# A change to a kernel

A Trainium2 kernel in raw Bass. Each change is traced through the code before it is run; then its result is given, and at the end why.

## The inputs

From the reference program:

~~~python
D_MODEL = 1024
BATCH = 1
SEQ = 256
DEPTH = 1
NORM_EPS = 1e-5
GLA_HEADS = 4
GLA_DK = 128
GLA_DV = 256
GLA_GATE_RANK = 16
GLA_TAU = 16.0
GLA_CHUNK = 64
SWA_Q_HEADS = 16
SWA_KV_HEADS = 2
SWA_GROUP = SWA_Q_HEADS // SWA_KV_HEADS
SWA_HEAD_DIM = 64
SWA_WINDOW = 128
ROPE_THETA = 10000.0
N_EXPERTS = 32
TOP_K = 4
D_FF = D_MODEL
SWIGLU_LIMIT = 7.0
SWIGLU_ALPHA = 1.702
MOE_BLOCK = 256
SPLIT_SIZES = (
    GLA_HEADS * GLA_DK,
    GLA_HEADS * GLA_DK,
    GLA_HEADS * GLA_DV,
    GLA_HEADS * GLA_DV,
    GLA_GATE_RANK,
    SWA_Q_HEADS * SWA_HEAD_DIM,
    SWA_KV_HEADS * SWA_HEAD_DIM,
    SWA_KV_HEADS * SWA_HEAD_DIM,
    D_MODEL,
    D_MODEL,
)
D_IN = sum(SPLIT_SIZES)
kernel_name = "hybrid_gla_swa_sink_moe"
_drawn_inputs = setup_inputs
def setup_inputs(seed: int = 0) -> dict:
    key = jax.random.key(seed)
    ks = jax.random.split(key, 20)
    f32 = jnp.float32
    L = DEPTH
    def nrm(k, shape, scale):
        return jax.random.normal(k, shape, f32) * scale
    return {
        "x": nrm(ks[0], (BATCH, SEQ, D_MODEL), 1.0),
        "g_mix": 1.0 + nrm(ks[1], (L, D_MODEL), 0.02),
        "w_in": nrm(ks[2], (L, D_MODEL, D_IN), D_MODEL ** -0.5),
        "b_in": nrm(ks[3], (L, D_IN), 0.02),
        "w_gla_gate": nrm(ks[4], (L, GLA_GATE_RANK, GLA_HEADS * GLA_DK), GLA_GATE_RANK ** -0.5),
        "b_gla_gate": nrm(ks[5], (L, GLA_HEADS * GLA_DK), 0.5),
        "g_gla_head": 1.0 + nrm(ks[6], (L, GLA_DV), 0.02),
        "w_gla_out": nrm(ks[7], (L, GLA_HEADS * GLA_DV, D_MODEL), (GLA_HEADS * GLA_DV) ** -0.5),
        "sinks": nrm(ks[8], (L, SWA_Q_HEADS), 1.0),
        "w_swa_out": nrm(ks[9], (L, SWA_Q_HEADS * SWA_HEAD_DIM, D_MODEL), (SWA_Q_HEADS * SWA_HEAD_DIM) ** -0.5),
        "w_out": nrm(ks[10], (L, D_MODEL, D_MODEL), D_MODEL ** -0.5),
        "g_ffn": 1.0 + nrm(ks[11], (L, D_MODEL), 0.02),
        "w_router": nrm(ks[12], (L, D_MODEL, N_EXPERTS), D_MODEL ** -0.5),
        "b_router": nrm(ks[13], (L, N_EXPERTS), 0.01),
        "w_e1": nrm(ks[14], (L, N_EXPERTS, D_MODEL, 2 * D_FF), D_MODEL ** -0.5),
        "b_e1": nrm(ks[15], (L, N_EXPERTS, 2 * D_FF), 0.01),
        "w_e2": nrm(ks[16], (L, N_EXPERTS, D_FF, D_MODEL), D_FF ** -0.5),
        "b_e2": nrm(ks[17], (L, N_EXPERTS, D_MODEL), 0.01),
        "g_final": 1.0 + nrm(ks[18], (D_MODEL,), 0.02),
    }
def setup_inputs(seed=0):
    import zlib
    import numpy as np
    out = dict(_drawn_inputs(seed))
    spreads = {}
    factors = {'g_gla_head': 3.36, 'sinks': 3.502, 'b_e1': 8.0, 'b_e2': 8.0, 'g_final': 2.907}
    for name, (base, spread) in spreads.items():
        noise = np.random.default_rng([zlib.crc32(name.encode()), seed]).standard_normal(out[name].shape)
        drawn = base * np.exp(spread * noise) if base else spread * noise
        out[name] = __import__('jax').numpy.asarray(drawn.astype(out[name].dtype))
    for name, factor in factors.items():
        out[name] = (out[name] * factor).astype(out[name].dtype)
    return out
~~~

## The kernel

This version passes the check below. Parts that the changes do not touch are left out, as marked.

~~~python
from contextlib import ExitStack
import numpy as np
import concourse.bass as bass
from concourse import mybir
ALU = mybir.AluOpType
ACT = mybir.ActivationFunctionType
F32 = mybir.dt.float32
F32R = mybir.dt.float32r
BF16 = mybir.dt.bfloat16
U32 = mybir.dt.uint32
I32 = mybir.dt.int32
AX_X = mybir.AxisListType.X
P = 128
D = 1024
SEQ = 256
TT = SEQ // P
KT = D // P
EPS = 1e-5
GH, GDK, GDV = 4, 128, 256
# ... lines 20 to 22 left out
RANK = 16
QH, HD = 16, 64
# ... lines 25 to 27 left out
HG = 4
NGRP = QH // HG * TT
NEG = -1e30
NE = 32
TOPK = 4
SLOTS = 64
PASSES = SEQ // SLOTS
# ... lines 35 to 37 left out
BW = 512
# ... lines 39 to 56 left out
KH = KT // 2
# ... lines 58 to 61 left out
NPJ = 3
C_GMIX, C_BQ, C_BK, C_BGA, C_BGB, C_BGATE, C_GFFN, C_BLR = 0, 8, 12, 16, 24, 32, 36, 44
NCV = 45
R_SINK, R_HEAD, R_ROUTER = 0, 16, 272
NROW = 304
# ... lines 67 to 96 left out
def program(nc, x, wblk, wskv, wgate, cv, rows, brow, tab, wrout, be1, be2, gfin, wexp, out):
    with ExitStack() as ctx:
# ... lines 99 to 103 left out
        with ExitStack() as rounded:
            slots_R = [rounded.enter_context(nc.sbuf_tensor(f"slot{n}_R", [P, SLOTW], F32R)) for n in range(NSLOT)]
            HT_R, GV_R, GR_R = [
                rounded.enter_context(nc.sbuf_tensor(name + "_R", shapes[name], F32R)) for name in ("HT", "GV", "GR")]
            rounded.enter_context(nc.sbuf_tensor("not_rounded", [P, 3 * D], F32R))
            SQ_R, SQR_R = [
                rounded.enter_context(nc.sbuf_tensor(name + "_R", shapes[name], F32R)) for name in ("SQ", "SQR")]
# ... lines 111 to 114 left out
        GRX = sb("GRX", [P, 5 * D])
        GR = GRX[:, 0:2 * D].rearrange("p (i d) -> p i d", i=TT)
        EXT1 = GRX[:, D:5 * D]
        X = GRX[:, 2 * D:4 * D].rearrange("p (i d) -> p i d", i=TT)
# ... lines 119 to 122 left out
        SIG = sb("SIG", [P, D])
# ... lines 124 to 128 left out
        ROW = sb("ROW", [P, NROW])
        TAB = sb("TAB", [P, NTAB])
        WR = sb("WR", [P, KT, NE])
# ... lines 132 to 142 left out
        WG = in_tail(GH * GDK)
# ... lines 144 to 168 left out
        S_CNT, S_CMP, S_NP = small(152, 1), small(153, PASSES), small(157, 1)
# ... lines 170 to 175 left out
        HTL, HTL_R = (slot(HTL_SLOT, r).rearrange("p (k t) -> p k t", k=KT) for r in (False, True))
        qT = feature(SQ)
        HT2 = (HT_R[:], HTL_R)
# ... lines 179 to 217 left out
        PS = ctx.enter_context(nc.psum_tensor("PS", [P, 8, 512], F32))
        def bk(b, w=512, p=P):
            return PS[0:p, b, 0:w]
        x_in, ident_in, tab_in, cv_in, row_in = sem("x_in"), sem("ident_in"), sem("tab_in"), sem("cv_in"), sem("row_in")
        wg_in, wr_in, be1_in, be2_in, gfin_in = sem("wg_in"), sem("wr_in"), sem("be1_in"), sem("be2_in"), sem("gfin_in")
        unit_in = [sem(f"unit_in{q}") for q in range(len(W_SLOTS))]
        hi_ready = sem("hi_ready")
        lo_v, lo_p = sem("lo_v"), sem("lo_p")
        first_used = sem("first_used")
        bias_in = [sem(f"bias_in{q}") for q in range(2)]
        pj_full = [sem(f"pj_full{b}") for b in range(NPJ)]
        pj_free = [sem(f"pj_free{b}") for b in range(NPJ)]
        ssq0, var0, sd0 = sem("ssq0"), sem("var0"), sem("sd0")
        diag_ready, rsr_full, xt_full, ht_raw, ht_hi, ht_ready = (
            sem("diag_ready"), sem("rsr_full"), sem("xt_full"), sem("ht_raw"), sem("ht_hi"), sem("ht_ready"))
# ... lines 233 to 239 left out
        gr_sig, gr_ready, gr_last = sem("gr_sig"), sem("gr_ready"), sem("gr_last")
# ... lines 241 to 247 left out
        rsp_in, rsp_ready, rsb_full, grs_ready = sem("rsp_in"), sem("rsp_ready"), sem("rsb_full"), sem("grs_ready")
# ... lines 249 to 255 left out
        resid_done, cnt_read = sem("resid_done"), sem("cnt_read")
# ... lines 257 to 271 left out
        def w_unit(u, rounded=False):
            return slot(W_SLOTS[w_slot(u)], rounded)[:, 0:unit_width(u)]
        def h_unit(u, rounded=False):
            return slot(H_SLOTS[(u - (NU - len(H_SLOTS))) % len(H_SLOTS)], rounded)[:, 0:unit_width(u)]
        def unit_width(u):
            return KH * (SKVW if BLOCKS[u // 2] == "skv" else BW)
        def by_pool(u):
            return u % 2 == 1 or u == 18
        def split_done(eng, u):
            n = sum(by_pool(m) == by_pool(u) for m in range(u + 1))
            eng.wait_ge(lo_p if by_pool(u) else lo_v, n + by_pool(u))
            if u == 0:
                eng.wait_ge(lo_p, 1)
# ... lines 285 to 292 left out
        def multiplied(eng, u):
            if u % 2 == 0:
                eng.wait_ge(first_used, u // 2 + 1)
            elif BLOCKS[u // 2] == "skv":
                eng.wait_ge(lr_full, 1)
            else:
                eng.wait_ge(pj_full[u % NPJ], u // NPJ + 1)
# ... lines 300 to 302 left out
        def _(sp):
            for i in range(TT):
                sp.dma_start(X[:, i, :], x[i * P:(i + 1) * P, :]).then_inc((x_in, x_in1)[i], 16)
            def bias(n):
                sp.dma_start(BRW[:, n % 2, :], brow[n:n + 1, :].partition_broadcast(P)).then_inc(bias_in[n % 2], 16)
            def first_chunk(c):
                s, dst = slot_of(c)
                if c == 0:
                    sp.wait_ge(gla_o, GH)
                    sp.wait_ge(sw_out, NGRP)
                if EARLY <= c < NCHUNK:
                    for n in (2 * s, 2 * s + 1):
                        if n in W_SLOTS:
                            multiplied(sp, NU - len(W_SLOTS) + W_SLOTS.index(n))
                        elif n in H_SLOTS:
# ... lines 318 to 320 left out
            for u in range(NU):
                if u >= len(W_SLOTS):
                    multiplied(sp, u - len(W_SLOTS))
                if BLOCKS[u // 2] == "skv":
                    sp.dma_start(w_unit(u), wskv[u % 2]).then_inc(unit_in[w_slot(u)], 16)
                else:
                    sp.dma_start(w_unit(u), wblk[u - 2 * (u >= 6)]).then_inc(unit_in[w_slot(u)], 16)
# ... lines 328 to 366 left out
            for i in range(TT):
                sp.wait_ge(out_ready, i + 1)
                sp.dma_start(out[i * P:(i + 1) * P, BW:D], OUTB[:, i, BW:D]).then_inc(out_done, 16)
# ... lines 370 to 373 left out
        @block.gpsimd
        def _(pool):
            nc.gpsimd.memset(PTG[:], 0.0).then_inc(gla_zero, 1)
            pool.wait_ge(hi_ready, 1)
# ... lines 378 to 386 stand in the diff
                pool.wait_ge(gr_sig, u - 13)
                nc.gpsimd.tensor_tensor(part, part, SIG[:, m * BW:(m + 1) * BW], ALU.mult).then_inc(gr_half, 1)
                pool.wait_ge(gr_half, u - 13)
                pv = part.rearrange("p (h d) -> p h d", h=2)
                nc.gpsimd.tensor_tensor(pv, pv, ROW[:, R_HEAD:R_HEAD + GDV].unsqueeze(1).broadcast_to([P, 2, GDV]),
                                        ALU.mult).then_inc(gr_ready, 1)
            for u in range(NU):
                if u == 21:
                    gr_finish(16)
                if by_pool(u):
                    pool.wait_ge(hi_ready, u + 1)
                    quarter = unit_width(u) // 4
                    for n in range(4):
                        part = slice(n * quarter, (n + 1) * quarter)
# ... lines 401 to 406 stand in the diff
                    nc.gpsimd.tensor_copy(TRIB[:, 0, :], TAB[:, T_TRI:T_TRI + P]).then_inc(tri_ready, 1)
                    nc.gpsimd.memset(TRIB[:, 1, :], 1.0).then_inc(tri_ready, 1)
                if u in (19, 20):
                    gr_finish(u - 5)
# ... lines 411 to 414 left out
            for q in range(2 * TT):
# ... lines 416 to 419 left out
                nc.gpsimd.tensor_tensor(left, x_part, hi, ALU.subtract).then_inc(rest1, 1)
                pool.wait_ge(xp2, q + 1)
                nc.gpsimd.tensor_tensor(lo, left, mid, ALU.subtract).then_inc(xp3, 1)
            pool.wait_ge(chunk_used, HELD)
            pool.dma_start(GF, gfin.partition_broadcast(P)).then_inc(gfin_in, 16)
        @block.tensor
        def _(pe):
            mm = nc.tensor.matmul
# ... lines 428 to 430 left out
            for a in range(4):
# ... lines 432 to 435 left out
                if a == 1:
                    pe.wait_ge(diag_ready, TT)
                    for i in range(TT):
                        last = mm(PS[:, 3, i * P:(i + 1) * P], TAB[:, T_ONE:T_ONE + P], DIAG[:, i * P:(i + 1) * P],
# ... lines 440 to 448 left out
            def dense(i, hooks={}):
                name = BLOCKS[i]
                token = name in TOKEN_MAJOR
                src = {"gl": OA2, "sw": OB2, "wo": MIX2}.get(name[:2], HT2)
                w = KVW if name == "skv" else BW
                width = SKVW if name == "skv" else BW
                banks = []
                for kh in range(2):
                    u = 2 * i + kh
                    split_done(pe, u)
                    ws = (h_unit(u, True), w_unit(u, True))
                    if name[:2] == "wo":
                        pe.wait_ge(mix_lo, 2 * (kh + 1))
                    def chain(dst, left, right):
                        for k in range(KH):
                            for a, b in ((0, 0), (1, 0), (0, 1)):
                                last = mm(dst, left(k, a), right(k, b), start=(kh == 0 and k == 0 and a + b == 0 and first),
                                          stop=(kh == 1 and k == KH - 1 and b == 1), skip_group_check=True)
                        return last
                    for half in range(2):
                        if kh == 0:
                            banks.append(pj_bank())
                        b = banks[half]
                        first = True
                        if token:
                            last = chain(bk(b, w), lambda k, p: src[p][:, KH * kh + k, half * P:(half + 1) * P],
                                         lambda k, p: ws[p][:, k * width:k * width + w])
                        else:
                            for f in range(2):
                                first = f == 0
                                c = (2 * half + f) * P
                                last = chain(PS[:, b, f * SEQ:(f + 1) * SEQ], lambda k, p: ws[p][:, k * width + c:k * width + c + P],
                                             lambda k, p: src[p][:, KH * kh + k, :])
                        if kh == 1:
                            last.then_inc(pj_full[b], 1)
                        elif half == 1 and name != "skv":
                            last.then_inc(first_used, 1)
                        if half == 1 and name == "skv":
                            first = True
                            last = chain(PS[:, 3, 0:SEQ], lambda k, p: ws[p][:, k * width + KVW:(k + 1) * width],
                                         lambda k, p: src[p][:, KH * kh + k, :])
                            last.then_inc(lr_full if kh else first_used, 1)
                        for step in hooks.get((kh, half), ()):
                            step()
            def transpose16(get_src, full):
                for a in range(4):
                    for q in range(4):
                        k, i = 2 * a + q // 2, q % 2
                        last = nc.tensor.transpose(PS[:, 4 + a, q * P:(q + 1) * P], get_src(i, k), ident)
# ... lines 498 to 522 stand in the diff
            def gate_input():
                pe.wait_ge(lr_ready, 1)
                pe.wait_ge(wg_in, 16)
                for h in range(GH):
                    last = mm(PS[:, 6 + h // 2, (h % 2) * SEQ:(h % 2 + 1) * SEQ], WG[0:RANK, h * GDK:(h + 1) * GDK],
                              LRT[0:RANK, :], start=True, stop=True)
# ... lines 529 to 540 left out
            def scores(n):
                i, g4 = n // (NGRP // TT), n % (NGRP // TT)
# ... lines 543 to 549 left out
                for hh in range(HG):
                    h = HG * g4 + hh
                    p0 = (h % 2) * HD
                    last = mm(PS[:, 4 + hh % 2, (hh // 2) * SEQ:(hh // 2) * SEQ + ns],
# ... lines 554 to 556 left out
            def probs_t(n):
                i = n // (NGRP // TT)
# ... lines 559 to 567 left out
            def values(n):
                i, g4 = n // (NGRP // TT), n % (NGRP // TT)
# ... lines 570 to 574 left out
                for hh in range(HG):
                    for st in range(i + 1):
                        last = mm(PS[:, 3, hh * HD:(hh + 1) * HD], PTS[:, n % 2, hh, st * P:(st + 1) * P],
                                  KVRAW[:, st, P + kv * HD:P + (kv + 1) * HD], start=(st == 0), stop=(st == i))
                last.then_inc(sw_o, 1)
            def swa_slot(n):
                def run(n=n):
                    if 0 <= n - 2 < NGRP:
                        values(n - 2)
                    if 0 <= n - 1 < NGRP:
                        probs_t(n - 1)
                    if n < NGRP:
# ... lines 587 to 593 left out
            def attention_t():
                pe.wait_ge(sw_out, NGRP)
# ... lines 596 to 638 left out
            def new_x_t(n):
                for i in range(TT):
                    evacuated(pe, 2 * (NB - 2 + n) + i)
                    for k in range(KH * n, KH * (n + 1)):
# ... lines 643 to 646 left out
            def logits(n):
                if n == 0:
                    pe.wait_ge(xnT_ready, 2)
                for k in range(KH * n, KH * (n + 1)):
                    if k % 2 == 0:
                        pe.wait_ge(xnT_ready, k // 2 + 1)
                    for i in range(TT):
                        last = mm(PS[:, 4 + i, 0:NE], xnT[:, k, i * P:(i + 1) * P], WR[:, k, :],
                                  start=(k == 0), stop=(k == KT - 1))
                return last
            pe.wait_ge(wr_in, 16)
            dense(NB - 1, {(0, 1): [lambda: new_x_t(0)], (1, 0): [lambda: logits(0)]})
            def residual(i, n):
                return mm(bk(2 * i + n), ident, X[:, i, n * BW:(n + 1) * BW], start=True, stop=True, skip_group_check=True)
# ... lines 661 to 669 left out
            mm(PS[:, 4, 0:NE], tri, MK[:, 0, :], start=True, stop=True)
            mm(PS[:, 4, NE:2 * NE], tri, MK[:, 1, :], start=True, stop=False)
            mm(PS[:, 4, NE:2 * NE], ones, MK[:, 0, :], start=False, stop=True)
            mm(PS[:, 4, 2 * NE:3 * NE], ones, MK[:, 0, :], start=True, stop=False)
            mm(PS[:, 4, 2 * NE:3 * NE], ones, MK[:, 1, :], start=False, stop=True).then_inc(rank_full, 1)
            def gather_scale():
                for n in range(3 * TT):
                    last = mm(PS[:, 5, SEQ:SEQ + SLOTS], RSP[:, n % TT, n // TT, :], SEL[:, n % TT, :],
                              start=(n == 0), stop=(n == 3 * TT - 1))
                last.then_inc(rsb_full, 1)
            def gather():
                for k in range(KT):
                    for n in range(3 * TT):
                        last = mm(PS[:, 7, k * SLOTS:(k + 1) * SLOTS], XP[n // TT][:, n % TT, k * P:(k + 1) * P],
                                  SEL[:, n % TT, :], start=(n == 0), stop=(n == 3 * TT - 1))
                last.then_inc(xg_full, 1)
            def scatter(i):
                for n in range(2):
                    rows = slice(n * SLOTS, (n + 1) * SLOTS)
                    last = mm(bk(2 * i + n), SELT[rows, i * P:(i + 1) * P], Y[rows, :],
                              start=False, stop=True, skip_group_check=True)
                return last
            def both_halves(b, lhsT, rhs, start, stop):
                for g in range(2):
                    last = mm(PS[g * SLOTS:(g + 1) * SLOTS, b, :], lhsT, rhs[:, g * 512:(g + 1) * 512],
# ... lines 695 to 698 left out
            gather_scale()
            pe.wait_ge(xp2, 2 * TT)
            pe.wait_ge(xp3, 2 * TT)
            gather()
            pe.wait_ge(be1_ready, 1)
            pe.wait_ge(be2_ready, 1)
            pe.wait_ge(cnt_read, 1)
            def expert(turn, j):
                e = turn * UNROLL + j
                first = isinstance(turn, int)
                def chunk(c):
                    n = j * CH + c
                    s, data = slot_of(n) if first and n < NCHUNK else refill(n)
                    if first and n < NCHUNK:
                        pe.wait_ge(slot_in[s], 16)
                    elif first and n < HELD:
# ... lines 715 to 722 left out
                for n in range(2):
                    both_halves(4 + n, SELE, BE1[:, n * D:(n + 1) * D], True, False)
                pe.wait_ge(xt_ready, e + 1)
                for c in range(CH1):
                    w = chunk(c)
                    for kk in range(2):
                        k = 2 * c + kk
                        for n in range(2):
                            last = both_halves(4 + n, XT[:, k, :], w[:, (2 * kk + n) * D:(2 * kk + n + 1) * D],
                                               False, k == KT - 1)
                    if c == 0:
                        pe.wait_ge(y_ready, e + 1)
                        for g in range(2):
                            last = mm(PS[g * SLOTS:(g + 1) * SLOTS, 6, :], SELE, BE2[:, g, :], start=True, stop=False)
# ... lines 737 to 752 left out
                for c in range(CH2):
                    w = chunk(CH1 + c)
                    for kk in range(4):
                        f = 4 * c + kk
                        o = (2 * (f % 4) + f // 4) * SLOTS
                        last = both_halves(6, AT[:, o:o + SLOTS], w[:, kk * D:(kk + 1) * D],
# ... lines 759 to 774 left out
        def _(act):
            fn = nc.scalar.activation
            steps = [0]
            def link(ins):
                steps[0] += 1
                ins.then_inc(act_step, 1)
                act.wait_ge(act_step, steps[0])
            def split(u):
# ... lines 783 to 785 left out
                fn(h_unit(u, True), w_unit(u), ACT.Copy).then_inc(hi_ready, 1)
# ... lines 787 to 800 left out
            for a in range(4):
                act.wait_ge(ht_raw, 2 * (a + 1))
                fn(HT_R[:, 2 * a:2 * a + 2, :], HTL[:, 2 * a:2 * a + 2, :], ACT.Copy).then_inc(ht_hi, 1)
# ... lines 804 to 809 left out
            fn(LRT[0:RANK, :], PS[0:RANK, 3, 0:SEQ], ACT.Identity, bias=col(C_BLR, p=RANK)).then_inc(lr_ready, 1)
            def feature_major(i, dst, c, func):
                for half in range(2):
                    u = 2 * i + half
                    act.wait_ge(pj_full[u % NPJ], u // NPJ + 1)
# ... lines 815 to 848 left out
            def gr_sigmoid(u):
# ... lines 850 to 853 left out
                fn(SIG[:, m * BW:(m + 1) * BW], GR[:, m, n * BW:(n + 1) * BW], ACT.Sigmoid).then_inc(gr_sig, 1)
# ... lines 855 to 886 left out
            act.wait_ge(gr_last, 1)
# ... lines 888 to 942 left out
            fn(RSP, S_RP[:, :, 0:3].unsqueeze(3).broadcast_to([P, TT, 3, P]), ACT.Copy).then_inc(rsp_ready, 1)
# ... lines 944 to 948 left out
            with act.Fori(0, passes) as b:
                with act.Fori(0, NE) as e:
# ... lines 951 to 954 left out
                    fn(AT, bk(4), ACT.Copy).then_inc(at_ready, 1)
                    act.wait_ge(selT_full, done + 1)
                    act.wait_ge(scattered, done + 1)
                    act.wait_ge(grs_ready, done + 2)
                    fn(SELT[0:SLOTS, :], PS[0:SLOTS, 5, 0:SEQ], ACT.Copy).then_inc(selT_a, 1)
                    act.wait_ge(chunk_used, done * CH + CH)
                    fn(Y, bk(6), ACT.Copy).then_inc(y_ready, 1)
            preload(ACT.Sqrt)
            def squares(i):
                act.wait_ge(moe_done, i + 1)
                for n in range(2):
                    fn(OUTB[:, i, n * BW:(n + 1) * BW], bk(2 * i + n), ACT.Square,
# ... lines 967 to 983 left out
        def _(dve):
            v = nc.vector
            steps = [0]
            def link(ins):
                steps[0] += 1
                ins.then_inc(dve_step, 1)
                dve.wait_ge(dve_step, steps[0])
# ... lines 991 to 993 left out
            def rest(u):
                dve.wait_ge(hi_ready, u + 1)
                v.tensor_tensor(w_unit(u, True), w_unit(u), h_unit(u, True).bitcast(F32), ALU.subtract).then_inc(lo_v, 1)
            mean_eps(S_SS, S_VAR, D, ssq0, TT, var0)
# ... lines 998 to 1004 left out
            link(v.tensor_copy(RSR, PS[:, 3, 0:SEQ]))
            for a in range(4):
                dve.wait_ge(xt_full, a + 1)
# ... lines 1008 to 1023 stand in the diff
                if part == 2:
                    v.tensor_copy(places[0], raw).then_inc(done, 1)
                else:
                    link(v.tensor_copy(places[0], raw))
                    link(v.tensor_copy(places[2 - part], places[0]))
                    link(v.tensor_tensor(raw, raw, places[0], ALU.subtract))
# ... lines 1030 to 1032 left out
            def biases2(part):
                dve.wait_ge(be2_in, 16)
                bias_part(part, BE2, BE2R, 1, be2_ready)
            def token_major(u, dst, w, done=None):
# ... lines 1037 to 1039 left out
                dve.wait_ge(pj_full[u % NPJ], u // NPJ + 1)
                v.tensor_tensor(dst, bk(u % NPJ, w), BRW[:, n % 2, 0:w], ALU.add).then_inc(pj_free[u % NPJ], 1)
            cos = TAB[:, T_COS:T_COS + TT * HALF].rearrange("p (i d) -> p i d", i=TT)
            sin = TAB[:, T_SIN:T_SIN + TT * HALF].rearrange("p (i d) -> p i d", i=TT)
            def rotate(src, dst, n, i, done):
                t1 = SIG[:, 0:n * HALF].rearrange("p (h d) -> p h d", h=n)
                t2 = SIG[:, BW:BW + n * HALF].rearrange("p (h d) -> p h d", h=n)
                c = cos[:, i, :].unsqueeze(1).broadcast_to([P, n, HALF])
                s = sin[:, i, :].unsqueeze(1).broadcast_to([P, n, HALF])
                v.tensor_tensor(t1, src[:, :, 0, :], c, ALU.mult)
                link(v.tensor_tensor(t2, src[:, :, 1, :], s, ALU.mult))
                for d in dst:
                    last = v.tensor_tensor(d[:, :, 0, :], t1, t2, ALU.subtract)
# ... lines 1053 to 1065 left out
            for u in range(6):
# ... lines 1067 to 1073 left out
                if 0 < u < 4:
                    rest(2 * u + 2)
            rotate_queries(1)
            def decay_sums():
                dve.wait_ge(gate_sp, 1)
                link(v.scalar_tensor_tensor(W2, TMP, 0.0, W1, ALU.min, ALU.subtract))
# ... lines 1080 to 1082 left out
            def block_exponents():
                bh = B.rearrange("p (h t) -> p h t", h=GH)
                v.tensor_tensor(W0.rearrange("p (h t) -> p h t", h=GH)[:, :, 0:P],
                                bh[:, :, P - 1:P].broadcast_to([P, GH, P]), bh[:, :, 0:P], ALU.subtract).then_inc(decay_in, 1)
                for w, half in ((W1, 64), (W2, 32)):
                    n = GH * SEQ // (2 * half)
                    wv = w.rearrange("p (n s t) -> p n s t", s=2, t=half)
                    bv = B.rearrange("p (n s t) -> p n s t", s=2, t=half)
                    ref = bv[:, :, 0, half - 1:half].broadcast_to([P, n, half])
                    v.tensor_tensor(wv[:, :, 0, :], ref, bv[:, :, 0, :], ALU.subtract)
                    v.tensor_tensor(wv[:, :, 1, :], bv[:, :, 1, :], ref, ALU.subtract).then_inc(decay_in, 1)
# ... lines 1094 to 1098 left out
            def decay_products(level):
# ... lines 1100 to 1106 left out
                elif level < 3:
                    w, half = ((W1, 64), (W2, 32))[level - 1]
                    dve.wait_ge(decay_out, level + 1)
                    a, q, k = (t.rearrange("p (n s t) -> p n s t", s=2, t=half) for t in (w, GQT, GKT))
# ... lines 1111 to 1124 left out
            rest(10)
            decay_sums()
            rest(12)
            dve.wait_ge(kt_full, 1)
            v.tensor_copy(KTT[:].rearrange("p g t -> p (g t)"), bk(3)).then_inc(kt_ready, 1)
# ... lines 1130 to 1133 left out
            def swa_mask(n):
                i, g4 = n // (NGRP // TT), n % (NGRP // TT)
                q, ns = n % 2, (i + 1) * P
                dve.wait_ge(sw_s, n + 1)
                m = (mask[:, P:SEQ] if i == 0 else mask).unsqueeze(1).broadcast_to([P, 2, ns])
# ... lines 1139 to 1144 left out
                link(v.tensor_reduce(S_MX[q], SS[:, q, :, 0:ns], AX_X, ALU.max))
                sink = ROW[:, R_SINK + HG * g4:R_SINK + HG * (g4 + 1)]
                link(v.tensor_tensor(S_MX[q], S_MX[q], sink, ALU.max))
                v.tensor_scalar(S_NM[q], S_MX[q], -1.0, None, ALU.mult)
                v.tensor_tensor(S_DS[q], sink, S_MX[q], ALU.subtract).then_inc(sw_max, 1)
            def swa_pt(n):
                i = n // (NGRP // TT)
# ... lines 1152 to 1154 left out
            def swa_out(n):
                i, g4 = n // (NGRP // TT), n % (NGRP // TT)
# ... lines 1157 to 1160 left out
                link(v.tensor_tensor(S_DEN[q], S_SUM[q], S_ES[q], ALU.add))
                link(v.reciprocal(S_RD[q], S_DEN[q]))
                dve.wait_ge(sw_o, n + 1)
                v.tensor_tensor(SQR[:, i, g4 * HG * HD:(g4 + 1) * HG * HD].rearrange("p (a b d) -> p b a d", a=2, b=2),
# ... lines 1165 to 1170 stand in the diff
                u = 10 + n
                evac = u % 2 == 1 and u < 18
                if evac:
                    dst, c = (GV, (u - 10) // 2 * BW) if u < 14 else (GR, (u - 14) // 2 * BW)
# ... lines 1175 to 1180 stand in the diff
                    swa_pt(n - 1)
                if n < NGRP:
                    swa_mask(n)
                if evac:
                    token_major(u, dst[:, 1, c:c + BW], BW)
                if not by_pool(n + 13):
                    rest(n + 13)
                if n == 0:
                    block_exponents()
                elif n == 1:
# ... lines 1191 to 1193 left out
            def rest_t(pair, full, done):
                dve.wait_ge(full, 4)
                for a in range(4):
                    hi = pair[0][:, 2 * a:2 * a + 2, :].bitcast(F32)
                    if done is obt_lo:
                        dve.wait_ge(obt_hi, a + 1)
                    else:
# ... lines 1201 to 1212 stand in the diff
            dve.wait_ge(gla_sc, 1)
            sc = PS[:, 4:8, :]
            v.tensor_copy(PTG[:, :, 0, :], sc[:, :, 0:P])
            tiles = sc[:, :, P:P + SEQ].rearrange("p h (i c) -> p h i c", i=TT)
# ... lines 1217 to 1220 left out
            for q in range(4):
                s = slice(32 * q, 32 * q + 32)
                last = v.tensor_tensor(PTG[s, :, 1:3, 32 * q:32 * q + 32], tiles[s, :, :, 96:128],
                                       TAB[s, T_DIAG:T_DIAG + 32].unsqueeze(1).unsqueeze(1).broadcast_to([32, GH, TT, 32]), ALU.mult)
            last.then_inc(gla_pt, 1)
            mean_eps(S_GS, S_GVAR, GDV, gla_sq, GH * TT, gla_var)
# ... lines 1227 to 1229 left out
            dve.wait_ge(gr_last, 1)
            for h in range(GH):
                for i in range(TT):
                    g = GR[:, i, h * GDV:(h + 1) * GDV]
                    n = TT * h + i
                    v.scalar_tensor_tensor(g, PS[:, 4 + h, i * GDV:(i + 1) * GDV], S_GRS[:, n:n + 1], g,
                                           ALU.mult, ALU.mult).then_inc(gla_oa, 1)
            rest(26)
            rest(28)
            rest_t(OA2, oat_full, oat_lo)
            biases1(0)
            rest(30)
            for i in (13, 14):
                for half in range(2):
                    u, c = 2 * i + half, 2 * (i - 13) + half
# ... lines 1245 to 1254 stand in the diff
                                MIX2[0][:, 2 * c:2 * c + 2, :].bitcast(F32).rearrange("p k t -> p (k t)"),
                                ALU.subtract).then_inc(mix_lo, 1)
            for i in (15, 16):
                for half in range(2):
                    u, c = 2 * i + half, 2 * (i - 15) + half
                    evacuated(dve, 2 * (11 + c // 2) + half)
                    dve.wait_ge(pj_full[u % NPJ], u // NPJ + 1)
                    v.tensor_tensor(GB[c], bk(u % NPJ), GB[c], ALU.mult).then_inc(pj_free[u % NPJ], 1)
                    evacuated(dve, u)
                    v.tensor_tensor(MIX[c], MIX[c], GB[c], ALU.add).then_inc(mix_ready, 1)
# ... lines 1265 to 1270 stand in the diff
                    rest(36)
            v.memset(SELT[0:SLOTS, :], 0.0).then_inc(selT_a, 1)
            v.memset(SELT[SLOTS:P, :], 0.0).then_inc(selT_b, 1)
            gffn = col(C_GFFN, KT)
            for i in (17, 18):
                for m in range(TT):
                    u = 2 * i + m
                    xs = X[:, m, (i - 17) * BW:(i - 16) * BW]
                    dve.wait_ge(pj_full[u % NPJ], u // NPJ + 1)
                    v.tensor_tensor(xs, bk(u % NPJ), xs, ALU.add).then_inc(pj_free[u % NPJ], 1)
                if i == 18:
                    dve.wait_ge(ssq1, 2 * TT)
                    link(v.tensor_reduce(S_SS, S_SQ.rearrange("p (i n) -> p i n", i=TT), AX_X, ALU.add))
                    v.tensor_scalar(S_VAR, S_SS, 1.0 / D, EPS, ALU.mult, ALU.add).then_inc(var1, 1)
                for a in range(2 * (i - 17), 2 * (i - 16)):
                    dve.wait_ge(xnT_full, a + 1)
                    v.tensor_tensor(xnT[:, 2 * a:2 * a + 2, :], PS[:, 4 + a, :].rearrange("p (k t) -> p k t", k=2),
                                    gffn[:, 2 * a:2 * a + 2].unsqueeze(2).broadcast_to([P, 2, SEQ]), ALU.mult).then_inc(xnT_ready, 1)
            dve.wait_ge(sd1, 1)
            link(v.reciprocal(S_RS, S_SD))
            rs, left = (a.unsqueeze(2) for a in (S_RS, S_RE))
            link(v.tensor_copy(S_RP[:, :, 0:1], rs))
            link(v.tensor_tensor(left, rs, S_RP[:, :, 0:1], ALU.subtract))
            link(v.tensor_copy(S_RP[:, :, 1:2], left))
            v.tensor_tensor(S_RP[:, :, 2:3], left, S_RP[:, :, 1:2], ALU.subtract).then_inc(rsp_in, 1)
            dve.wait_ge(lg_full, 1)
            for i in range(TT):
                last = v.scalar_tensor_tensor(LG[:, i, :], PS[:, 4 + i, 0:NE], S_RS[:, i:i + 1],
                                              ROW[:, R_ROUTER:R_ROUTER + NE], ALU.mult, ALU.add)
# ... lines 1300 to 1307 left out
            experts = TAB[:, T_IOTA:T_IOTA + NE].unsqueeze(1).broadcast_to([P, TOPK, NE])
            for i in range(TT):
                last = v.tensor_tensor(OH[:, i], experts, IDX[i][:, 0:TOPK].unsqueeze(2).broadcast_to([P, TOPK, NE]),
                                       ALU.is_equal)
            link(last)
            v.tensor_reduce(MK, OH.rearrange("p i k e -> p i e k"), AX_X, ALU.max).then_inc(mask_ready, 1)
# ... lines 1314 to 1320 left out
            scale_bank = PS[:, 5, SEQ:SEQ + SLOTS].unsqueeze(1).broadcast_to([P, KT, SLOTS])
            iota = TAB[:, T_IOTA:T_IOTA + SLOTS].unsqueeze(1).broadcast_to([P, TT, SLOTS])
            iota2 = TAB[:, T_IOTA:T_IOTA + SLOTS].unsqueeze(1).unsqueeze(1).broadcast_to([P, TT, 2, SLOTS])
            def spread(a):
                return a.broadcast_to([P, a.shape[1], SLOTS])
            def spread2(a):
                return a.unsqueeze(3).broadcast_to([P, TT, 2, SLOTS])
            def hot(a):
# ... lines 1329 to 1334 stand in the diff
            dve.wait_ge(xg_full, 1)
            v.tensor_tensor(XT, x_bank, GRS, ALU.mult).then_inc(xt_ready, 1)
            v.memset(RK[:, :, PASSES * NE:PASSES * NE + 1], 1e6)
# ... lines 1338 to 1344 stand in the diff
            v.tensor_copy(NBI[:], S_NP).then_inc(np_ready, 1)
            dve.wait_ge(eg_ready, TT)
            for i in range(TT):
                last = v.reciprocal(S_RG[i], S_ES4[i])
# ... lines 1349 to 1353 left out
            link(v.tensor_tensor(OG, OH, gates.unsqueeze(3).broadcast_to(top), ALU.mult))
            link(v.tensor_reduce(GT_, OG.rearrange("p i k e -> p i e k"), AX_X, ALU.add))
# ... lines 1356 to 1359 left out
            with dve.Fori(0, passes) as b:
                with dve.Fori(0, NE) as e:
# ... lines 1362 to 1370 left out
                    v.tensor_scalar(GLU, bk(4), LIMIT, None, ALU.min).then_inc(glu_ready, 1)
                    v.tensor_scalar(LIN, bk(5), -LIMIT, LIMIT, ALU.max, ALU.min).then_inc(u_read, 1)
# ... lines 1373 to 1380 left out
                    v.tensor_tensor(GRS, scale_bank, spread(gffn.unsqueeze(2)), ALU.mult).then_inc(grs_ready, 1)
                    dve.wait_ge(grs_ready, done + 2)
# ... lines 1383 to 1388 left out
            for i in range(TT):
                dve.wait_ge(moe_done, i + 1)
                for n in range(2):
                    dve.wait_ge(ssqf, 2 * i + max(n, i) + 1)
                    if n == 1 - i:
                        link(v.tensor_tensor(S_SS[:, i:i + 1], S_SQ[:, 2 * i:2 * i + 1], S_SQ[:, 2 * i + 1:2 * i + 2], ALU.add))
                        v.tensor_scalar(S_VAR[:, i:i + 1], S_SS[:, i:i + 1], 1.0 / D, EPS, ALU.mult, ALU.add).then_inc(varf, 1)
                    v.tensor_tensor(X[:, i, n * BW:(n + 1) * BW], bk(2 * i + n), GF[:, n * BW:(n + 1) * BW],
# ... lines 1397 to 1401 left out
                v.tensor_scalar(OUTB[:, i, BW:D], X[:, i, BW:D], S_RS[:, i:i + 1], None, ALU.mult).then_inc(out_ready, 1)
def kernel(**inputs):
# ... lines 1404 to 1406 left out
    x = f["x"].reshape(SEQ, D)
# ... lines 1408 to 1410 left out
    for name, size in (("gq", 512), ("gk", 512), ("gv", 1024), ("gr", 1024), ("lr", 16), ("sq", 1024),
# ... lines 1412 to 1441 left out
    rows = np.concatenate([sinks, f["g_gla_head"][0], f["b_router"][0]])[None, :]
# ... lines 1443 to 1467 left out
~~~

## The check

Each version is built for the chip and then run in the instruction-level simulator with its race detector on. The run must end, and the outputs must be finite and agree with the reference within bounds. A version can fail by a data race, a semaphore race, a deadlock, NaN or inf, wrong values, a read of memory that it has not written, or a refusal by the build. The simulator fills memory that was never written with NaN and refuses most reads of bytes that still belong to an earlier tile. The race detector takes semaphore waits and drains, with what follows from them, as order. Queue order serves between TensorE's matmuls and transposes, except in the row-tile case below; on another engine it does not order a compute instruction's write after an earlier compute instruction's read, whatever the distance. It also counts as data races, when nothing orders them, two engines on one PSUM bank and 32-partition quadrant, reads included; two matmuls from different row tiles of one tiling mode into one bank and quadrant; and two Pool instructions in which different Q7 cores both read or both write the same 16 partitions, the cores being counted from each operand's start partition. A wait on an engine's compute instruction covers its earlier compute instructions. Most reads of SBUF or PSUM bytes last written under another tensor's name are refused, padding included.

## Change 1, to the kernel above

~~~diff
--- before.py
+++ after.py
@@ -378,9 +378,6 @@
             half = unit_width(0) // 2
             nc.gpsimd.tensor_tensor(w_unit(0, True)[:, half:2 * half], w_unit(0)[:, half:2 * half],
                                     h_unit(0, True)[:, half:2 * half].bitcast(F32), ALU.subtract).then_inc(lo_p, 1)
-            pool.dma_start(ROW[:], rows.partition_broadcast(P)).then_inc(row_in, 16)
-            pool.dma_start(WG[0:RANK, :], wgate).then_inc(wg_in, 16)
-            pool.dma_start(WR[:], wrout).then_inc(wr_in, 16)
             def gr_finish(u):
                 n, m = (u - 14) // 2, u % 2
                 part = GR[:, m, n * BW:(n + 1) * BW]
@@ -401,6 +398,10 @@
                         last = nc.gpsimd.tensor_tensor(w_unit(u, True)[:, part], w_unit(u)[:, part],
                                                        h_unit(u, True)[:, part].bitcast(F32), ALU.subtract)
                     last.then_inc(lo_p, 1)
+                if u == 5:
+                    pool.dma_start(WG[0:RANK, :], wgate).then_inc(wg_in, 16)
+                    pool.dma_start(ROW[:], rows.partition_broadcast(P)).then_inc(row_in, 16)
+                    pool.dma_start(WR[:], wrout).then_inc(wr_in, 16)
                 if u == 17:
                     pool.wait_ge(row_in, 16)
                     pool.wait_ge(tab_in, 16)
@@ -498,25 +499,24 @@
                     last.then_inc(full, 1)
             def first_block():
                 banks = [pj_bank(), pj_bank()]
-                terms = (((0, 0), (1, 0), (0, 1)), ((0, 0), (0, 1), (1, 0)))
-                for u in range(2):
-                    for term, (a, b) in enumerate(terms[u]):
-                        if a + b == 0:
-                            pe.wait_ge(hi_ready, u + 1)
-                        elif b:
-                            split_done(pe, u)
-                        w = (h_unit(u, True), w_unit(u, True))[b]
-                        for k in range(KH):
-                            if k % 2 == 0 and a + b == 0:
-                                pe.wait_ge(ht_hi, 2 * u + k // 2 + 1)
-                            elif k % 2 == 0 and a:
-                                pe.wait_ge(ht_ready, 2 * u + k // 2 + 1)
-                            for half in range(2):
-                                last = mm(bk(banks[half]), HT2[a][:, KH * u + k, half * P:(half + 1) * P],
-                                          w[:, k * BW:(k + 1) * BW], start=(u + term + k == 0),
-                                          stop=(u == 1 and term == 2 and k == KH - 1), skip_group_check=True)
-                                if term == 2 and k == KH - 1 and (u or half):
-                                    last.then_inc(pj_full[banks[half]] if u else first_used, 1)
+                terms = ((0, 0, 0), (0, 1, 0), (1, 0, 0), (0, 0, 1), (1, 1, 0), (1, 0, 1))
+                for u, a, b in terms:
+                    if a + b == 0:
+                        pe.wait_ge(hi_ready, u + 1)
+                    elif b:
+                        split_done(pe, u)
+                    w = (h_unit(u, True), w_unit(u, True))[b]
+                    for k in range(KH):
+                        if k % 2 == 0 and a + b == 0:
+                            pe.wait_ge(ht_hi, 2 * u + k // 2 + 1)
+                        elif k % 2 == 0 and a:
+                            pe.wait_ge(ht_ready, 2 * u + k // 2 + 1)
+                        for half in range(2):
+                            last = mm(bk(banks[half]), HT2[a][:, KH * u + k, half * P:(half + 1) * P],
+                                      w[:, k * BW:(k + 1) * BW], start=(u + a + b + k == 0),
+                                      stop=(u == 1 and b == 1 and k == KH - 1), skip_group_check=True)
+                            if b == 1 and k == KH - 1 and (u or half):
+                                last.then_inc(pj_full[banks[half]] if u else first_used, 1)
             first_block()
             dense(1)
             dense(2)
@@ -1008,16 +1008,16 @@
                 for k in range(2 * a, 2 * a + 2):
                     v.scalar_tensor_tensor(HTL[:, k, :], PS[:, 4 + a, (k % 2) * SEQ:(k % 2 + 1) * SEQ],
                                            col(C_GMIX + k), RSR, ALU.mult, ALU.mult).then_inc(ht_raw, 1)
-                if a == 1 or a == 3:
+                if a == 3:
+                    half = unit_width(0) // 2
+                    dve.wait_ge(hi_ready, 1)
+                    v.tensor_tensor(w_unit(0, True)[:, 0:half], w_unit(0)[:, 0:half],
+                                    h_unit(0, True)[:, 0:half].bitcast(F32), ALU.subtract).then_inc(lo_v, 1)
+                if a % 2 == 1:
                     for n in range(a - 1, a + 1):
                         dve.wait_ge(ht_hi, n + 1)
                         v.tensor_tensor(HT2[1][:, 2 * n:2 * n + 2, :], HTL[:, 2 * n:2 * n + 2, :],
                                         HT_R[:, 2 * n:2 * n + 2, :].bitcast(F32), ALU.subtract).then_inc(ht_ready, 1)
-                if a == 1:
-                    half = unit_width(0) // 2
-                    dve.wait_ge(hi_ready, 1)
-                    v.tensor_tensor(w_unit(0, True)[:, 0:half], w_unit(0)[:, 0:half],
-                                    h_unit(0, True)[:, 0:half].bitcast(F32), ALU.subtract).then_inc(lo_v, 1)
             rest(2)
             def bias_part(part, dst, raw, base, done):
                 places = [dst[(base + n) % 3 * NE:((base + n) % 3 + 1) * NE] for n in range(3)]
@@ -1165,6 +1165,13 @@
                                 PS[:, 3, 0:HG * HD].rearrange("p (b a d) -> p b a d", a=2, b=2),
                                 S_RD[q].rearrange("p (b a) -> p b a", a=2).unsqueeze(3).broadcast_to([P, 2, 2, HD]),
                                 ALU.mult).then_inc(sw_out, 1)
+            def gr_finish():
+                dve.wait_ge(gr_sig, 4)
+                g = GR[:, 1, BW:D]
+                link(v.tensor_tensor(g, g, SIG[:, BW:D], ALU.mult))
+                gv = g.rearrange("p (h d) -> p h d", h=2)
+                v.tensor_tensor(gv, gv, ROW[:, R_HEAD:R_HEAD + GDV].unsqueeze(1).broadcast_to([P, 2, GDV]),
+                                ALU.mult).then_inc(gr_last, 1)
             dve.wait_ge(row_in, 16)
             DECAY_SLOTS = [2, 3, 5, 7]
             for n in range(NGRP + 2):
@@ -1175,6 +1182,8 @@
                     token_major(u - 1, dst[:, 0, c:c + BW], BW)
                 if n == NGRP:
                     swa_pt(n - 1)
+                if n == NGRP + 1:
+                    gr_finish()
                 if n - 2 >= 0:
                     swa_out(n - 2)
                 if 0 <= n - 1 < NGRP - 1:
@@ -1201,12 +1210,6 @@
                         dve.wait_ge(oat_hi, a + 1)
                     v.tensor_tensor(pair[1][:, 2 * a:2 * a + 2, :], PS[:, 4 + a, :].rearrange("p (k t) -> p k t", k=2), hi,
                                     ALU.subtract).then_inc(done, 1)
-            dve.wait_ge(gr_sig, 4)
-            g = GR[:, 1, BW:D]
-            link(v.tensor_tensor(g, g, SIG[:, BW:D], ALU.mult))
-            gv = g.rearrange("p (h d) -> p h d", h=2)
-            v.tensor_tensor(gv, gv, ROW[:, R_HEAD:R_HEAD + GDV].unsqueeze(1).broadcast_to([P, 2, GDV]),
-                            ALU.mult).then_inc(gr_last, 1)
             rest_t(OB2, obt_full, obt_lo)
             rest(24)
             dve.wait_ge(gla_zero, 1)
@@ -1245,10 +1248,12 @@
                     evacuated(dve, 2 * (9 + c // 2) + half)
                     dve.wait_ge(pj_full[u % NPJ], u // NPJ + 1)
                     v.tensor_tensor(MIX[c], bk(u % NPJ), MIX[c], ALU.mult).then_inc(pj_free[u % NPJ], 1)
-                biases2(i - 13)
                 if i == 13:
+                    biases2(0)
+                    rest(32)
+                else:
                     biases1(1)
-                rest(2 * i + 6)
+                    biases2(1)
             def mix_rest(c):
                 dve.wait_ge(mix_hi, c + 1)
                 v.tensor_tensor(MIX2[1][:, 2 * c:2 * c + 2, :].rearrange("p k t -> p (k t)"), MIX[c],
@@ -1265,6 +1270,7 @@
                 for half in range(2):
                     mix_rest(2 * (i - 15) + half)
                 if i == 15:
+                    rest(34)
                     biases1(2)
                     biases2(2)
                     v.memset(Y, 0.0).then_inc(y_ready, 1)
@@ -1329,6 +1335,7 @@
                 return TAB[0:3 * NE, a].broadcast_to([3 * NE, SLOTS])
             v.tensor_tensor(SEL, iota, spread(RK[:, :, 0:1]), ALU.is_equal).then_inc(sel_ready, 1)
             v.tensor_copy(SELE, hot(slice(T_HOT, T_HOT + 1))).then_inc(sele_ready, 1)
+            v.tensor_reduce(S_CNT, PS[:, 4, 2 * NE:3 * NE], AX_X, ALU.max).then_inc(cnt_read, 1)
             dve.wait_ge(rsb_full, 1)
             v.tensor_tensor(GRS, scale_bank, spread(gffn.unsqueeze(2)), ALU.mult).then_inc(grs_ready, 1)
             dve.wait_ge(grs_ready, 1)
@@ -1338,7 +1345,6 @@
             for b in range(1, PASSES):
                 last = v.tensor_scalar(RK[:, :, b * NE:(b + 1) * NE], RK[:, :, 0:NE], float(-b * SLOTS), None, ALU.add)
             link(last)
-            v.tensor_reduce(S_CNT, PS[:, 4, 2 * NE:3 * NE], AX_X, ALU.max).then_inc(cnt_read, 1)
             dve.wait_ge(cnt_read, 1)
             link(v.tensor_scalar(S_CMP, TAB[:, T_THR:T_THR + PASSES], S_CNT, None, ALU.is_lt))
             link(v.tensor_reduce(S_NP, S_CMP, AX_X, ALU.add))
~~~

### Trace

1. The diff in order:
   - Pool: the DMAs into ROW, WG and WR (`row_in`, `wg_in`, `wr_in`) move from before the unit loop to after unit 5.
   - PE `first_block`: the six passes over two banks get a new order (`hi_ready`, `ht_hi`, `ht_ready`, `lo_v`/`lo_p`, `first_used`, `pj_full`).
   - DVE: the first half of unit 0's remainder (`lo_v`) moves from a==1 to a==3, ahead of HT remainders 2 and 3.
   - DVE: GR's last quarter becomes `gr_finish()`, called at n == NGRP+1 before `swa_out` (`gr_sig`, `gr_last`).
   - DVE: `biases1(1)` moves to i=14, and `rest(34)` moves from i=14 to i=15.
   - DVE: the S_CNT reduction of PS bank 4, columns 64:96 (`cnt_read`), moves from after XT and the RK lines to before `rsb_full`.

2. Could the Pool DMAs deadlock? Before them Pool handles units 1, 3 and 5, the last with `pool.wait_ge(hi_ready, 6)`. The source index `wblk[u - 2 * (u >= 6)]` places `skv` at units 4 and 5. The printed `wg_in` reader is `gate_input`, which first waits `lr_ready`, itself a product of skv and so of unit 5. DVE waits `row_in` only before the attention loop, Pool at u==17, and PE waits `wr_in` before the last dense block. Each wait is later than unit 5's split. The increments and destinations are unchanged.

3. `first_block`, term by term. (0,0,0) waits `hi_ready` 1 and `ht_hi` 1, 2. (0,1,0) waits `ht_ready` 1, 2. (1,0,0) waits `hi_ready` 2 and `ht_hi` 3, 4. (0,0,1) waits `lo_v` 1 and `lo_p` 1. (1,1,0) waits `ht_ready` 3, 4. (1,0,1) waits `lo_p` 2. Each operand is covered. `start=(u + a + b + k == 0)` is true once per bank, at k=0 of the first term, so each bank's bits are cleared once. `stop` falls in the last term.

4. Is `first_used` too early? It fires in (0,0,1), k=3, half=1. Unit 0's other terms, (0,0,0) and (0,1,0), precede it, and matmuls complete in program order. `pj_full` fires on both banks in (1,0,1), after every unit 1 term. Slot reuse stays guarded.

5. DVE counterpart. At a==1 it makes `ht_ready` 1, 2. At a==3 it waits `hi_ready` 1, makes `lo_v` 1, then `ht_ready` 3, 4. All four transposes stand before `first_block` on PE, so `xt_full` 4 needs nothing from the block. `rest(2)`, which might wait for a reused slot, comes after everything the block needs from DVE. PE now needs `hi_ready` 2 before `first_used`; this would matter only with one H slot, whose list is not printed.

6. `gr_finish`, with NGRP = 4*2 = 8. Unit 17 is evacuated into GR[:,1,BW:D] at n=7. The call is at n=9, and `dve.wait_ge(gr_sig, 4)` orders ACT's sigmoid of it before the multiply. The in-place multiply is linked before the head-gain multiply. ROW was awaited before the loop. Pool's quarters are units 14 to 16, hence disjoint.

7. Could that wait hold up `sw_out` 8 in a cycle? DVE passed `rest(20)` (`hi_ready` 21) at n=7, so Pool's `hi_ready` 20 need for unit 19 is met, and its `gr_finish(14)` and `(15)` can free SIG. ACT would have to place its fourth sigmoid behind the OB transposes for a cycle. Those ACT lines are left out, so no cycle is shown. `gr_last` no longer covers `swa_out(7)`; what ACT touches after it is also left out.

8. `rest(34)`. DVE now reaches it after units 30, 31 and `mix_rest(0)`, `mix_rest(1)`. Only `dense(17)` consumes it, and that block also waits `mix_lo` 2 before its first matmul, which the same two `mix_rest` calls supply. The DVE rests remain 32, 34, 36, so the `lo_v` counts name the same units. ACT work needing unit 34 multiplied already depended on `mix_lo`. That closes the cycle question.

9. Biases: `biases1(0)` has already passed its input wait. `biases1(1)` and `biases2(1)` use separate destinations and raw tiles, and parts 0, 1, 2 keep their order.

10. S_CNT. Bank 4 holds the rank sums. The reduction's operand is one PSUM tensor, legal for VectorE. PE's next printed writes are bank 5 (`gather_scale`) and bank 7 (`gather`), so neither meets this read; the bank 4 matmuls of `expert` come behind PE's `cnt_read` wait. The later `dve.wait_ge(cnt_read, 1)` still orders S_CNT's reader.

11. What did PE's `pe.wait_ge(cnt_read, 1)` cover before? A wait on an engine's compute instruction covers its earlier compute instructions. The increment stood after `v.tensor_tensor(GRS, scale_bank, ...)`, and `scale_bank` is PS[:,5,256:320]. Now the increment precedes that instruction, so the wait no longer covers DVE's bank 5 read.

12. PE next executes, for expert 0, `both_halves(4 + n, SELE, BE1[...], True, False)` with n=0, 1. The n=1 pass writes bank 5, columns 0:512, partitions 0:64 and 64:128, over the scale bank itself. The printed waits between `gather_scale` and there are `xp2`, `xp3`, `be1_ready`, `be2_ready` and `cnt_read`. The xp ones come from the splitting of X, and the bias ones from DVE's earlier i=15 pass. `xt_ready`, which would cover GRS, is awaited only after these matmuls.

13. Does another wait restore the order? In later turns ACT waits `grs_ready, done + 2` before the SELT copy, so a PE wait on `selT_a` would carry it. For expert 0 the SELT memsets already give `selT_a` and `selT_b` their first counts, long before GRS. Lines 715 to 722 are left out and might hold a `grs_ready` wait; that cannot be read here. On the printed lines nothing orders DVE's bank 5 read before PE's write, though `gather` sits between them in time. The Trainium skill's PSUM page ("PSUM — Partial Sum Buffer") says two engines on one bank and quadrant must be separated by a semaphore, since the hardware does not arbitrate.

14. Weighing: the earlier hunks close on printed waits, apart from ACT's unseen placement of the fourth sigmoid. The strongest suspicion is the lost cover of `cnt_read`: GRS reading bank 5 against expert 0's BE1 matmuls. The forecast is a data race there, with real doubt left by the omitted lines of `expert`.

Verdict before the run: it fails with a data race (chance of passing: 42 in 100).

### Result

The version failed with a data race.

~~~text
PsumBankConflict: PSUM bank conflict (core 0): PE WRITE(PS) and the earlier DVE READ(PS) both use PSUM bank 5, partitions 0-31, and nothing orders them: the earlier instruction is DVE instruction #273 and engine PE is only synchronized with DVE instructions through #272.
Prior Instruction I-4918 : DVE TensorTensor wait:S[rsb_full]>=1 out=[dt.float32@KTT_set:[[512, 128], [1, 512]]] in=[dt.float32@PS_set+2816:[[4096, 128], [0, 8], [1, 64]], dt.float32@CV_set+36:[[45, 128], [1, 8], [0, 64]]] op=AluOpType.mult  update:S[grs_ready]++1
Current Instruction I-2846 :  PE Matmult out=[dt.float32@PS_set+2560:[[4096, 64], [1, 512]]] in=[dt.bfloat16@BE1_set+1024:[[2048, 96], [1, 512]], dt.bfloat16@PTG_set+2688:[[3072, 96], [1, 64]]] start_tensor_calc=True stop_tensor_calc=False tile_size=(128, 64) tile_position=(0, 0) 
~~~

## Trying a fix

Steps 11 and 12 found this: DVE #273 is the `GRS` multiply reading bank 5, `cnt_read` reaches only #272, and PE's `BE1` matmul writes that bank. PE must wait for `grs_ready` 1, which leaves the `S_CNT` reduction at its new early place.

~~~diff
--- before.py
+++ after.py
@@ -704,4 +704,5 @@
             pe.wait_ge(be2_ready, 1)
             pe.wait_ge(cnt_read, 1)
+            pe.wait_ge(grs_ready, 1)
             def expert(turn, j):
                 e = turn * UNROLL + j
~~~

The first `grs_ready` increment is on the multiply itself, so the wait orders its bank 5 read before expert 0's writes. DVE needs only `rsb_full` for it, which PE signals earlier, so no cycle arises. Later increments follow DVE's own wait on the first. The moved increment also stopped covering the `XT` and `RK` instructions; `xt_ready` covers `XT`, while an `RK` reader in the omitted `expert` lines remains a small risk. Chance of passing: 87 in 100.

The patched version passed the check.

The run confirms that a PE wait on `grs_ready` closes the reported bank 5 pair, and that no fault hidden behind it shows; the patched version was not run on a chip. It cures the fault and keeps all of change 1. It gives up one possible overlap: expert 0's bank 4 bias matmuls also wait for the `GRS` multiply, as before the change. No run tested the other hunks alone.

## Why change 1 failed

The rule that decides the case is in the stated check: a wait on an engine's compute instruction covers its earlier compute instructions. Before the change `cnt_read` stood after the `GRS` multiply and so protected its bank 5 read, although it was named for `S_CNT`.

The hazard is also real on a chip (not run): the Trainium skill's PSUM page says that an overlap raises an error and corrupts reads. PE runs `gather()` in between, but that does not order the two accesses.

The trace in hindsight. Steps 11 and 12 decided it, and they hold: they worked out what the `cnt_read` wait covered and found the bank 5 overwrite. Step 13 left open whether the omitted lines of `expert` held a `grs_ready` wait; the result settles that no omitted line orders this pair. Step 7 rested on ACT lines left out. The patched version keeps that hunk and passes, so the suspected cycle over the fourth sigmoid does not occur in the simulator. Step 5's doubt about a single H slot is settled the same way. Its "only" was too narrow: with a single W slot the load of unit 1 would wait for `first_used` and close the same cycle. The pass rules that out too.

To carry over. When an instruction that carries a semaphore increment moves earlier on its engine, list the instructions it passes, and check whether a waiter relied on that increment to cover any of their reads or writes, in SBUF or PSUM. In PSUM, count every access to the same bank and quadrant.
